# A change to a kernel

A Trainium2 kernel in raw Bass. Each change is traced through the code before it is run; then its result is given, and at the end why.

## The inputs

From the reference program:

~~~python
D_MODEL = 1024
BATCH = 1
SEQ = 1024
DEPTH = 1
DN_HEADS = 4
DN_DK = 128
DN_DV = 128
CONV_K = 4
CHUNK = 64
DSA_HEADS = 8
DSA_DH = 64
Q_RANK = 256
KV_RANK = 128
IDX_HEADS = 8
IDX_DIM = 64
TOPK_MAX = 256
Q_BLOCK = 128
NUM_BUCKETS = 32
MAX_DISTANCE = 128
MEM_LEN = 256
X_HEADS = 4
X_DH = D_MODEL // X_HEADS
D_FF = -(-8 * D_MODEL // (3 * 256)) * 256
EPS = 1e-6
DN_QK_W = DN_HEADS * DN_DK
DN_V_W = DN_HEADS * DN_DV
PROJ_SIZES = (DN_QK_W, DN_QK_W, DN_V_W, DN_V_W, DN_HEADS, DN_HEADS, Q_RANK, KV_RANK, IDX_DIM, IDX_HEADS)
PROJ_OUT = sum(PROJ_SIZES)
MIX_WIDTH = DN_V_W + DSA_HEADS * DSA_DH
DEPTH_2 = 2
D_MIX = D_MODEL
FOX_HEADS = 8
FOX_HEAD_DIM = 64
FOX_W = FOX_HEADS * FOX_HEAD_DIM
MLA_HEADS = 8
MLA_NOPE = 64
MLA_ROPE = 32
MLA_V = 64
MLA_W = MLA_HEADS * MLA_V
Q_LORA = 256
KV_LORA = 128
ROPE_THETA = 10000.0
IN_SIZES = (FOX_W, FOX_W, FOX_W, FOX_HEADS, FOX_W,
            Q_LORA, KV_LORA, MLA_ROPE, MLA_W)
_drawn_inputs = setup_inputs
def setup_inputs(seed=0):
    out = dict(first_inputs(seed))
    for name, value in second_inputs(seed + 1).items():
        if name != "x":
            out[name + "_2"] = value
    return out
def setup_inputs(seed=0):
    import zlib
    import numpy as np
    out = dict(_drawn_inputs(seed))
    spreads = {}
    factors = {'dn_norm_g': 6.552,
     'q_norm_g': 4.763,
     'kv_norm_g': 8.0,
     'kidx_ln_g': 4.658,
     'kidx_ln_b': 5.944,
     'g_xattn': 8.0,
     'g_mem': 8.0,
     'g_ffn': 4.178,
     'g_final': 3.095,
     'norm_g_2': 8.0,
     'b_ada_2': 5.47,
     'q_norm_g_2': 8.0,
     'w_uq_2': 2.744,
     'kv_norm_g_2': 8.0,
     'final_g_2': 2.782}
    for name, (base, spread) in spreads.items():
        noise = np.random.default_rng([zlib.crc32(name.encode()), seed]).standard_normal(out[name].shape)
        drawn = base * np.exp(spread * noise) if base else spread * noise
        out[name] = __import__('jax').numpy.asarray(drawn.astype(out[name].dtype))
    for name, factor in factors.items():
        out[name] = (out[name] * factor).astype(out[name].dtype)
    return out
~~~

## The kernel

This version passes the check below. Parts that the changes do not touch are left out, as marked.

~~~python
from contextlib import ExitStack, contextmanager
import numpy as np
import concourse.bass as bass
from concourse import mybir
F32 = mybir.dt.float32
F32R = mybir.dt.float32r
I32 = mybir.dt.int32
BF16 = mybir.dt.bfloat16
ALU = mybir.AluOpType
ACT = mybir.ActivationFunctionType
AX_X = mybir.AxisListType.X
ds = bass.ds
P = 128
BANK = 512
SEQ = 1024
D = 1024
KD = D // P
NT = SEQ // P
HALVES = SEQ // BANK
EPS = 1e-6
DN_HEADS, DN_DK = 4, 128
# ... lines 22 to 24 left out
PAIRS = H8 // 2
Q_RANK, KV_RANK = 256, 128
KQ = Q_RANK // P
# ... lines 28 to 59 left out
HANKEL = BAND + P
# ... lines 61 to 109 left out
class Stage:
# ... lines 111 to 114 left out
    def ps(self, name, shape):
        return self.scope.enter_context(self.nc.psum_tensor(self.nc.get_next_instruction_name() + name, shape, F32))
# ... lines 117 to 129 left out
def stage(nc):
    with ExitStack() as scope:
        st = Stage(nc, scope)
        yield st
        for numbers in number_ranges(st.sems):
            nc.gpsimd.sem_clear(numbers)
        nc.all_engine_barrier()
# ... lines 137 to 149 left out
    def __init__(self, st, nc, kt, dmas, ones, other=None, width=P, ahead=None):
        self.nc, self.kt, self.ones, self.made = nc, kt, ones, ahead is not None
# ... lines 152 to 168 left out
    def load(self, sp, i, b, cols, pieces, kt=None):
# ... lines 170 to 176 left out
    def split(self, pool, i, b, cols, kt=None):
# ... lines 178 to 191 left out
    def multiply(self, pe, i, b, cols, out, hi, lo, kt=None, norm=None):
        s, kt, nc = b % 2, kt or self.kt, self.nc
# ... lines 194 to 214 left out
def load_stage(nc, const, src, tiles, dst, small, row_sums):
    with stage(nc) as st:
        rows = [st.sb(f"rows{s}", [P, D]) for s in range(2)]
        tps = [st.ps(f"tps{s}", [P, KD, P]) for s in range(2)]
        unread = [st.sb(f"squares{s}", [P, D]) for s in range(2)]
        squared = st.two("squared")
        small_in, ident_in = st.sem("small_in"), st.sem("ident_in")
        row_in, turned, copied = st.two("row_in"), st.two("turned"), st.two("copied")
        with nc.Block() as block:
# ... lines 224 to 246 left out
            def _(act):
                for tile, at in small[1:]:
                    act.dma_start(tile, at).then_inc(small_in, 16)
                for i in range(tiles // 2):
                    for s in range(2):
# ... lines 252 to 255 left out
                        nc.scalar.activation(dst[:, :, ds((2 * i + s) * P, P)], tps[s][:, :, :], ACT.Copy).then_inc(copied[s], 1)
def keep_running(nc, n, out, stationary, moving):
    for _ in range(n):
        nc.tensor.matmul(out, stationary, moving, start=True, stop=True)
class InverseRoot:
    def __init__(self, st, nc, const, tiles, scale, diag, groups=1, psum=None):
        self.nc, self.const, self.tiles, self.scale, self.groups, self.slots = nc, const, tiles, scale, groups, len(diag)
        self.var, self.root, self.inv, self.fix = (st.sb(f"{n}_tok", [P, groups * tiles]) for n in ("var", "root", "inv", "fix"))
        self.diag = [d[:, 0:tiles * P].rearrange("p (t n) -> p t n", t=tiles) for d in diag]
        self.sums, self.wide = psum or (st.ps("token_sums", [P, groups * tiles])[:, :], [st.ps(f"spread{s}", [P, tiles * P])[:, :] for s in range(self.slots)])
        self.row_sums = None
        self.summed, self.scaled, self.rooted = st.sem("summed"), st.sem("scaled_sums"), st.sem("rooted")
        self.step, self.diag_ready, self.spread = st.sem("root_step"), st.sem("diag_ready"), st.sem("spread")
    def pe_sum(self, pe, g, squares):
        for t in range(self.tiles):
            at = g * self.tiles + t
            last = self.nc.tensor.matmul(self.sums[:, ds(at, 1)], squares[:, t * P:(t + 1) * P], self.const["c_ones"][:, 0:1], start=True, stop=True)
        last.then_inc(self.summed, 1)
    def act_root(self, act):
        act.wait_ge(self.scaled, 1)
        self.nc.scalar.activation(self.root[:, :], self.var[:, :], ACT.Sqrt).then_inc(self.rooted, 1)
    def dve_invert(self, dve):
        v = self.nc.vector
        if self.row_sums is None:
            dve.wait_ge(self.summed, self.groups)
        v.tensor_scalar(self.var[:, :], self.sums if self.row_sums is None else self.row_sums[:, :], self.scale, EPS, ALU.mult, ALU.add).then_inc(self.scaled, 1)
        self.dve_refine(dve)
# ... lines 283 to 290 left out
    def dve_diag(self, dve, g=0):
        wait(dve, self.spread, g - self.slots + 1)
        inv = self.inv[:, g * self.tiles:(g + 1) * self.tiles]
        self.nc.vector.tensor_tensor(self.diag[g % self.slots], tiled(self.const["c_ident"][:, :], self.tiles), bcast(inv, P), ALU.mult)\
            .then_inc(self.diag_ready, 1)
    def pe_spread(self, pe, g=0):
        pe.wait_ge(self.diag_ready, g + 1)
        diag, size = self.diag[g % self.slots].rearrange("p t n -> p (t n)"), self.tiles * P
        for at in range(0, size, BANK):
            part = slice(at, min(at + BANK, size))
            last = self.nc.tensor.matmul(self.wide[g % self.slots][:, part], self.const["c_ones"][:, :], diag[:, part], start=True, stop=True)
        last.then_inc(self.spread, 1)
class Normed:
    def __init__(self, st, nc, const, src, kt, n, gain, hi=None, lo=None, out=None, shift=None, scratch=None, psum=None, ssq=None, on_dve=False, row_sums=None):
        self.on_dve, self.ident = on_dve, const["c_ident"][:, :]
        self.nc, self.src, self.kt, self.gain, self.hi, self.lo, self.out, self.shift = nc, src, kt, gain, hi, lo, out, shift
        scratch = scratch or [st.sb(f"norm_scratch{s}", [P, n])[:, :] for s in range(5)]
        self.sq, self.ssq, self.normed, self.summed = scratch[0:2], scratch[2], scratch[0:4], ssq is not None or row_sums is not None
        if ssq is not None:
            self.ssq = ssq[:, :]
        self.ir = self.make_root(st, nc, const, n // P, 1.0 / (kt * P), [scratch[4]], psum and (psum[0], [psum[1]]))
        self.row_sums = self.ir.row_sums = row_sums
        self.squared, self.added = st.two("squared"), st.sem("added")
        self.scaled, self.rounded, self.split = st.sem("scaled"), st.sem("rounded"), st.two("split")
    def make_root(self, st, nc, const, tiles, scale, diag, psum):
        return InverseRoot(st, nc, const, tiles, scale, diag, psum=psum)
# ... lines 317 to 320 left out
    def act_squares(self, act):
        for k in range(0 if self.summed else self.kt):
            wait(act, self.added, k - 1)
            self.nc.scalar.activation(self.sq[k % 2], self.src[:, k, :], ACT.Square).then_inc(self.squared[k % 2], 1)
    def act_round(self, act, tiles=None):
        for k in tiles or range(self.kt if self.out is None else 0):
            act.wait_ge(self.scaled, k + 1)
            if self.shift is None:
                ins = self.nc.scalar.activation(self.hi[:, k, :], self.normed[k % 4], ACT.Copy)
            else:
                ins = self.nc.scalar.activation(self.hi[:, k, :], self.normed[k % 4], ACT.Identity, bias=self.shift[:, k:k + 1])
            ins.then_inc(self.rounded, 1)
    def act(self, act):
        self.act_squares(act)
        self.ir.act_root(act)
        self.act_round(act)
    def pe_sum(self, pe):
        if self.row_sums is not None:
            return
        if not self.summed:
            pe.wait_ge(self.added, self.kt)
        self.ir.pe_sum(pe, 0, self.ssq)
# ... lines 343 to 347 left out
    def dve_add(self, dve):
# ... lines 349 to 356 left out
    def dve_scale(self, dve):
# ... lines 358 to 370 left out
        for k in range(self.kt):
# ... lines 372 to 374 left out
            v.scalar_tensor_tensor(out=dst, in0=self.src[:, k, :], scalar=self.gain[:, k:k + 1], in1=self.ir.wide[0],
                                   op0=ALU.mult, op1=ALU.mult).then_inc(self.scaled, 1)
            rest(k - 1)
        rest(self.kt - 1)
    def dve(self, dve):
        self.dve_add(dve)
        self.ir.dve_invert(dve)
        self.ir.dve_diag(dve)
        self.dve_scale(dve)
    def pool(self, pool):
        for k in range(self.kt if self.out is None else 0):
            if self.on_pool(k):
                pool.wait_ge(self.rounded, k + 1)
                self.nc.gpsimd.tensor_tensor(self.lo[:, k, :], self.normed[k % 4], self.hi[:, k, :].bitcast(F32),
                                             ALU.subtract).then_inc(self.split[k % 2], 1)
class NormedTwice(Normed):
    def __init__(self, st, nc, const, src, kt, n, gain, hi, lo, shift, scratch, ssq, first_gain, ssq_gained):
        super().__init__(st, nc, const, src, kt, n, gain, hi=hi, lo=lo, shift=shift, scratch=scratch, ssq=ssq)
        self.const, self.ssq_gained, self.first_gain, self.second_gain = const, ssq_gained, first_gain, gain
# ... lines 394 to 398 left out
        return InverseRoot(st, nc, const, tiles, scale, diag, groups=2, psum=psum)
    def pe_sum(self, pe):
        self.ir.pe_sum(pe, 0, self.ssq_gained)
        self.ir.pe_sum(pe, 1, self.ssq)
    def dve(self, dve):
        v, ir, n = self.nc.vector, self.ir, self.ir.tiles
        v.tensor_tensor(self.gain[:, :], self.first_gain[:, :], self.second_gain, ALU.mult).then_inc(self.gains_set, 1)
        dve.wait_ge(ir.summed, 2)
        v.tensor_scalar(ir.var[:, n:], ir.sums[:, n:], ir.scale, EPS, ALU.mult, ALU.add).then_inc(self.vars_set, 1)
        v.tensor_scalar(ir.var[:, 0:n], ir.sums[:, 0:n], ir.scale, None, ALU.mult).then_inc(self.vars_set, 1)
        dve.wait_ge(self.vars_set, 2)
        v.scalar_tensor_tensor(out=ir.var[:, 0:n], in0=ir.var[:, n:], scalar=EPS, in1=ir.var[:, 0:n], op0=ALU.mult, op1=ALU.add).then_inc(ir.scaled, 1)
        ir.dve_refine(dve)
        ir.dve_diag(dve, 0)
        dve.wait_ge(self.gains_set, 1)
        self.dve_scale(dve)
    def dve_first_diag(self, dve):
        n = self.ir.tiles
# ... lines 417 to 419 left out
    def pe_first_spread(self, pe):
        pe.wait_ge(self.first_ready, 1)
        pe.wait_ge(self.scaled, self.kt)
        diag = self.first_diag.rearrange("p t n -> p (t n)")
        for at in range(0, SEQ, BANK):
            last = self.nc.tensor.matmul(self.ir.wide[0][:, at:at + BANK], self.const["c_ones"][:, :], diag[:, at:at + BANK], start=True, stop=True)
        last.then_inc(self.first_spread, 1)
    def dve_first(self, dve):
        dve.wait_ge(self.first_spread, 1)
# ... lines 429 to 472 stand in the diff
    return nc.vector.tensor_scalar(out, x, GRID_ROUND, GRID_ROUND, ALU.add, ALU.subtract)
class SquareSums:
    def __init__(self, st, nc, x_T, ssq, sq=None):
        self.nc, self.x_T, self.ssq = nc, x_T, ssq
        self.sq = sq or [st.sb(f"sum_sq{s}", [P, SEQ])[:, :] for s in range(2)]
        self.squared, self.added = st.two("sum_squared"), st.sem("sum_added")
    def act(self, act, i, b):
        wait(act, self.added, 2 * i + b - 1)
        self.nc.scalar.activation(self.sq[b], self.x_T[:, 2 * i + b, :], ACT.Square).then_inc(self.squared[b], 1)
    def dve(self, dve, i, b):
        dve.wait_ge(self.squared[b], i + 1)
        if isinstance(i, int) and i == b == 0:
            ins = self.nc.vector.tensor_copy(self.ssq[:, :], self.sq[b])
        else:
            wait(dve, self.added, 2 * i + b)
            ins = self.nc.vector.tensor_tensor(self.ssq[:, :], self.ssq[:, :], self.sq[b], ALU.add)
        ins.then_inc(self.added, 1)
def final_stage(nc, const, gain, x_T, ssq, out):
    with stage(nc) as st:
        rows = [st.sb(f"rows{s}", [P, D]) for s in range(2)]
        gain_row = st.sb("gain_row", [P, D])
        tps = [st.ps(f"tps{s}", [P, KD, P]) for s in range(2)]
        ir = InverseRoot(st, nc, const, NT, 1.0 / D, [])
        gain_in, turned, scaled, stored = st.sem("gain_in"), st.two("turned"), st.two("scaled"), st.two("stored")
        with nc.Block() as block:
            @block.tensor
            def _(pe):
                ir.pe_sum(pe, 0, ssq)
                for t in range(NT):
                    wait(pe, scaled[t % 2], t // 2)
                    for k in range(KD):
                        last = nc.tensor.transpose(tps[t % 2][:, k, :], x_T[:, k, t * P:(t + 1) * P], const["c_ident"][:, :])
                    last.then_inc(turned[t % 2], 1)
            @block.scalar
            def _(act):
                ir.act_root(act)
            @block.vector
            def _(dve):
# ... lines 511 to 513 left out
                for t in range(NT):
# ... lines 515 to 517 left out
                    nc.vector.scalar_tensor_tensor(out=rows[s][:, :], in0=tps[s][:, :, :].rearrange("p k n -> p (k n)"), scalar=ir.inv[:, t:t + 1],
                                                   in1=gain_row[:, :], op0=ALU.mult, op1=ALU.mult).then_inc(scaled[s], 1)
            @block.sync
            def _(sp):
                sp.dma_start(gain_row[:, :], gain.partition_broadcast(P)).then_inc(gain_in, 16)
                for t in range(NT):
                    s = t % 2
                    sp.wait_ge(scaled[s], t // 2 + 1)
# ... lines 526 to 528 left out
class MemoryNorm:
    def __init__(self, st, nc, const, src, gain, hi, lo):
        self.nc, self.const, self.src = nc, const, src
        self.rows = [st.sb(f"m_rows{s}", [P, D]) for s in range(MEM // P)]
        self.m_T = st.sb("m_T", [P, KD, MEM])
        self.tps, sums, wide = st.ps("m_tps", [P, KD, P]), st.ps("m_sums", [P, BANK]), st.ps("m_wide", [P, BANK])
        self.row_in, self.turned, self.copied = st.two("m_row_in"), st.sem("m_turned"), st.sem("m_copied")
# ... lines 536 to 550 left out
    def act(self, act, j):
        if j < 2:
            act.wait_ge(self.turned, j + 1)
            self.nc.scalar.activation(self.m_T[:, :, j * P:(j + 1) * P], self.tps[:, :, :], ACT.Copy).then_inc(self.copied, 1)
# ... lines 555 to 561 left out
    def dve(self, dve, j):
        if j == 2:
            self.norm.dve_add(dve)
        elif j == 4:
            self.norm.ir.dve_invert(dve)
            self.norm.ir.dve_diag(dve)
        elif j == 6:
            self.norm.dve_scale(dve)
def project_stage(nc, const, w, y_T, hi, lo, x_T, ssq, gate=None, saved=None, ahead=None, memory=None):
    with stage(nc) as st:
# ... lines 572 to 577 left out
        with nc.Block() as block:
# ... lines 579 to 588 left out
            def _(pool):
                for j in range(KD):
                    if j == 1 and ahead is not None:
                        pool.wait_ge(y_split.sem, KD - 2)
                    sw.split(pool, j // 2, j % 2, P)
# ... lines 594 to 613 left out
            def _(dve):
# ... lines 615 to 619 left out
                for j in range(KD):
                    dve.wait_ge(sw.used[j % 2], j // 2 + 1)
                    x_n, sums = x_T[:, j, :], acc[j % 2][:, :, :].rearrange("p h n -> p (h n)")
                    if gate is None:
                        nc.vector.tensor_tensor(x_n, x_n, sums, ALU.add).then_inc(added[j % 2], 1)
                    else:
                        nc.vector.scalar_tensor_tensor(out=x_n, in0=sums, scalar=gate[:, j:j + 1], in1=x_n, op0=ALU.mult, op1=ALU.add).then_inc(added[j % 2], 1)
# ... lines 627 to 638 left out
    def pool(self, pool):
        pool.wait_ge(self.loaded, 16)
        PIECE = 2 * P
        for n in range(KD * P // PIECE):
            part = slice(n * PIECE, (n + 1) * PIECE)
            self.nc.gpsimd.tensor_tensor(self.hi[:, part], self.raw[:, part], self.ones[:, 0:1].to_broadcast([P, PIECE]), ALU.mult).then_inc(self.rounded, 1)
            pool.wait_ge(self.rounded, n + 1)
            self.nc.gpsimd.tensor_tensor(self.lo[:, part], self.raw[:, part], self.hi[:, part].bitcast(F32), ALU.subtract)
# ... lines 647 to 792 left out
            def _(pe):
                norm.pe(pe, p_u[:, 0, :])
                for i in both_ends(pe, n_pairs):
                    gate_up(pe, i, 0)
                    gate_up(pe, i, 1)
                    down_mm(pe, i)
                keep_running(nc, 20, p_u[:, 0, :], hi[:, 0, 0:P], hi[:, 0, 0:BANK])
# ... lines 800 to 828 left out
        self.nc, self.dram, self.turns_T = nc, dram, turns_T
# ... lines 830 to 858 left out
    def act(self, act):
        R = slice(NOPE, QK)
        act.wait_ge(self.step, 8)
        self.nc.scalar.activation(self.sin[R, :], self.ang[R, :], ACT.Sin).then_inc(self.sines, 1)
        self.nc.scalar.activation(self.pos[R, :], self.ang[R, :], ACT.Sin, scale=0.5).then_inc(self.sines, 1)
class Modulation:
# ... lines 865 to 868 left out
        self.nc, self.dram, self.raw, self.c_row = nc, dram, raw, c_row
        self.mod, self.norm_gain, self.gain = mods
        self.w = dram["w_ada_2"].rearrange("l n k -> (l n) k")
        self.sums, self.part = st.sb("ada_sums", [P, LAYERS, self.TILES]), st.sb("ada_part", [P, self.SLOTS])
        self.bias = st.sb("ada_bias", [P, LAYERS, self.TILES])
        self.small_in, self.acted, self.gathered, self.biased = (st.sem(f"ada_{n}") for n in ("small_in", "acted", "gathered", "biased"))
        self.loaded, self.summed = ([st.sem(f"ada_{n}{s}") for s in range(self.SLOTS)] for n in ("loaded", "summed"))
# ... lines 876 to 879 left out
    def act(self, act):
        act.dma_start(self.c_row, self.dram["c_2"][0].partition_broadcast(P)).then_inc(self.small_in, 16)
        for layer in range(LAYERS):
            act.dma_start(self.bias[:, layer, :], self.dram["b_ada_2"][layer]).then_inc(self.small_in, 16)
            act.dma_start(self.norm_gain[:, layer, :], self.dram["norm_g_2"][layer]).then_inc(self.small_in, 16)
# ... lines 885 to 887 left out
    def dve(self, dve, turn, slots):
# ... lines 889 to 895 left out
        if slots[-1] == self.SLOTS - 1:
            for s in range(self.SLOTS):
                dve.wait_ge(self.summed[s], turn + 1)
            sums = self.sums[:, :, :].rearrange("p l n -> p (l n)")
# ... lines 900 to 907 left out
    def __init__(self, st, nc, const, heads, widths, dv, probs, probs_T, mask=None, sparse=None, grid=None, order=None, turned=False):
        self.nc, self.const, self.widths, self.dv, self.mask, self.sparse = nc, const, widths, dv, mask, sparse
        self.nt = len(widths)
        self.tiles = order or list(range(self.nt))
        self.n = n = heads * self.nt
        assert n % 4 == 0
        self.S = [st.ps(f"S{s}", [P, HALVES, BANK]) for s in range(2)]
# ... lines 915 to 917 left out
        self.neg_max, self.sums, self.inv = st.sb("neg_max", [P, 4]), st.sb("sums", [P, 4]), st.sb("inv", [P, 4])
        self.scores_ready, self.max_ready, self.probs_ready = st.two("scores_ready"), st.two("max_ready"), st.two("probs_ready")
        self.turned, self.summed, self.o_copied = st.two("probs_turned"), st.two("summed"), st.two("o_copied")
# ... lines 921 to 940 left out
        nc, before, after = self.nc, self.steps.before, self.steps.after
# ... lines 942 to 979 left out
        nc, before, after = self.nc, self.steps.before, self.steps.after
# ... lines 981 to 1059 left out
        nc, before, after = self.nc, self.steps.before, self.steps.after
# ... lines 1061 to 1085 left out
    def pool(self, pool, i):
        for u in range(self.n):
            s, head, t, w = self.unit(u)
            pool.wait_ge(self.on_grid[s], self.steps.after(i, u))
            self.nc.gpsimd.tensor_tensor(self.probs[u % self.depth][:, 0:w], self.probs[u % self.depth][:, 0:w], self.grid[u % self.depth][:, 0:w], ALU.subtract).then_inc(self.rest[s], 1)
# ... lines 1091 to 1099 left out
def blocks_stage(nc, const, hi, lo, blocks, save=None, norm=None):
# ... lines 1101 to 1108 left out
            def _(sp):
                for b, (cols, pieces, _) in enumerate(blocks):
                    sw.load(sp, 0, b, cols, pieces)
                if save is not None:
                    sp.dma_start(*save).then_inc(saved, 16)
                    sp.wait_ge(saved, 16)
            @block.gpsimd
            def _(pool):
                if norm:
                    pool.wait_ge(norm.ir.diag_ready, 1)
                for b, (cols, _, _) in enumerate(blocks):
                    sw.split(pool, 0, b, cols)
                    if norm and b == 0:
                        norm.pool(pool)
            @block.tensor
            def _(pe):
                if norm:
                    norm.pe(pe, acc[1][:, 0, :])
                for b, (cols, _, _) in enumerate(blocks):
                    wait(pe, copied[b % 2], copies.before(0, b))
                    sw.multiply(pe, 0, b, cols, [acc[b % 2][0:cols, h, :] for h in range(HALVES)], halves_of(hi), halves_of(lo),
                                norm=norm if b == 0 else None)
# ... lines 1131 to 1140 left out
            def _(dve):
                if norm:
                    norm.dve(dve)
# ... lines 1144 to 1153 left out
        turned = st.sb("turned_k", [QK, SEQ])
# ... lines 1155 to 1197 left out
            def _(act):
                norm.act(act)
                forget.act(act)
                for b in range(1, 1 + len(blocks)):
                    act.wait_ge(sw.used[b % 2], sw.steps.after(0, b))
                    nc.scalar.activation(y_T[:, b - 1, :], flat(acc[b % 2][:, :, :]), ACT.Silu).then_inc(gated[b % 2], 1)
# ... lines 1204 to 1222 left out
        self.nc, self.const, self.b_f, self.scratch, self.acc, self.used = nc, const, b_f, scratch, acc, used
# ... lines 1224 to 1232 left out
    def act(self, act):
        own, nc, z, t = Own(act, self.softplus), self.nc, self.z, self.t
        act.wait_ge(self.bias_in, 16)
        act.wait_ge(self.used, 1)
        own(nc.scalar.activation(z[:, :], self.acc[0:H8, :, :].rearrange("p h n -> p (h n)"), ACT.Identity, bias=self.bias[:, :]))
        own(nc.scalar.activation(t[:, :], z[:, :], ACT.Abs))
        own(nc.scalar.activation(t[:, :], t[:, :], ACT.Exp, scale=-1.0))
        own(nc.scalar.activation(t[:, :], t[:, :], ACT.Ln, bias=self.const["c_ones"][0:H8, 0:1]))
    def dve(self, dve):
        own, v, m, cum = Own(dve, self.running), self.nc.vector, self.m, self.cum
        dve.wait_ge(self.softplus, 4)
        own(v.tensor_scalar(m[:, :], self.z[:, :], 0.0, None, ALU.min))
        own(v.tensor_tensor(m[:, :], m[:, :], self.t[:, :], ALU.subtract))
        own(v.tensor_tensor_scan(cum[:, :], self.const["c_ones"][0:H8, 0:1].to_broadcast([H8, SEQ]), m[:, :], 0.0, ALU.mult, ALU.add))
class HalfBlocks:
    def __init__(self, st, nc, const, kt, pieces, slots=2, first=None):
# ... lines 1249 to 1286 left out
class PairedHeads:
    def __init__(self, st, nc, const, x_T, mask=None, against=None):
        self.nc, self.const, self.mask, self.against = nc, const, mask, against
        self.S = st.ps("S", [P, 2 * HALVES, BANK])
# ... lines 1291 to 1293 left out
        self.v_T, self.v_tok = x_T[:, 4, :], x_T[:, 5, :].rearrange("p (t n) -> p t n", n=P)
        self.probs_T = x_T[:, 6:8, :].rearrange("p a (t n) -> p (a t) n", n=2 * P)
        self.probs = [st.sb(f"probs{s}", [P, 2, SEQ]) for s in range(2)]
        self.neg_max, self.sums, self.inv = (st.sb(n, [P, 2, 2]) for n in ("neg_max", "sums", "inv"))
        self.scores_ready, self.masked, self.max_ready = st.sem("scores_ready"), st.sem("masked"), st.sem("max_ready")
        self.probs_ready, self.inverted, self.scaled = st.sem("probs_ready"), st.sem("inverted"), st.sem("scaled")
        self.turned, self.turned_out = st.sem("probs_turned"), st.sem("turned_out")
# ... lines 1301 to 1324 left out
        t, before, ident = u % NT, self.turns_before(u), self.const["c_ident"][:, :]
# ... lines 1326 to 1334 left out
        before = self.v_turns_before(i)
# ... lines 1336 to 1342 left out
        t, before = u % NT, self.turns_before(u)
# ... lines 1344 to 1355 left out
        t, before = u % NT, self.turns_before(u)
# ... lines 1357 to 1362 left out
        before = self.v_turns_before(i)
# ... lines 1364 to 1394 left out
    def dve_scale(self, dve, u):
        w, s = (u % NT + 1) * P, u % 2
        dve.wait_ge(self.probs_ready, 2 * (u + 1))
        self.nc.vector.reciprocal(self.inv[:, s, :], self.sums[:, s, :]).then_inc(self.inverted, 1)
        dve.wait_ge(self.inverted, u + 1)
        for h in range(2):
            probs = self.probs[s][:, h, 0:w]
            self.nc.vector.tensor_scalar(probs, probs, self.inv[:, s, h:h + 1], None, ALU.mult).then_inc(self.scaled, 1)
# ... lines 1403 to 1528 left out
            def _(pool):
                for n in range(len(columns)):
                    hb.split(pool, n, KD)
# ... lines 1532 to 1608 left out
def mla_stage(nc, const, dram, layer, q_hi, q_lo, kv_hi, kv_lo, key_rope, turns_T, y_T, x_T, next_w, ahead):
# ... lines 1610 to 1616 left out
    with stage(nc) as st:
# ... lines 1618 to 1641 left out
        with nc.Block() as block:
            @block.sync
            def _(sp):
                for n in range(4 * PAIRS):
                    hb.load(sp, n, depth(n % 4), pieces(n))
                next_block.sp(sp)
            @block.gpsimd
            def _(pool):
                for n in range(4 * PAIRS):
                    hb.split(pool, n, depth(n % 4))
                next_block.pool(pool)
# ... lines 1653 to 1701 left out
            def _(dve):
# ... lines 1703 to 1711 left out
                for u in range(PAIRS * NT):
# ... lines 1713 to 1716 left out
                    ph.dve_scale(dve, u)
# ... lines 1718 to 1720 left out
                ph.dve_gate(dve, 2 * PAIRS - 1, y_T[:, 2 * PAIRS - 1, BANK:])
TILE_AT = [P * t * (t + 1) // 2 for t in range(NT + 1)]
SELECT_FROM = TOPK // P
# ... lines 1724 to 1740 stand in the diff
        half = NT // 2
        keys = tok[:, :, 0:IDX_DIM]
        with nc.Block() as block:
            @block.sync
            def _(sp):
                sp.dma_start(g[:, :], dram["kidx_ln_g"]).then_inc(small_in, 16)
                sp.dma_start(b[:, :], dram["kidx_ln_b"]).then_inc(small_in, 16)
                sp.dma_start(table[:, :], dram["rel_bias"]).then_inc(table_in, 16)
                sp.dma_start(bucket[:, :], dram["c_bucket"]).then_inc(table_in, 16)
                sp.wait_ge(small_in, 32)
                sp.wait_ge(less, 3)
                sp.dma_start(bias_rows[0], rows_hi[:, :].bitcast(F32)).then_inc(stored, 16)
                sp.dma_start(bias_rows[1], rows_lo[:, :].bitcast(F32)).then_inc(stored, 16)
                sp.wait_ge(stored, 32)
            @block.tensor
            def _(pe):
                for s in range(2):
                    for t in range(half):
# ... lines 1759 to 1764 stand in the diff
                for t in range(NT):
                    last = nc.tensor.transpose(back[0:IDX_DIM, t // half, (t % half) * P:(t % half + 1) * P], xc[:, t, :], const["c_ident"][:, :])
                last.then_inc(returned, 1)
# ... lines 1768 to 1773 stand in the diff
                own(nc.vector.tensor_reduce(mean[:, :], keys, AX_X, ALU.add))
                own(nc.vector.tensor_scalar(mean[:, :], mean[:, :], 1.0 / IDX_DIM, None, ALU.mult))
                own(nc.vector.tensor_tensor(xc[:, :, :], keys, bcast(mean[:, :], IDX_DIM), ALU.subtract))
# ... lines 1777 to 1782 stand in the diff
                own(nc.vector.tensor_tensor(mean[:, :], mean[:, :], var[:, :], ALU.mult))
                own(nc.vector.tensor_scalar(mean[:, :], mean[:, :], -0.5, 1.5, ALU.mult, ALU.add))
                own(nc.vector.tensor_tensor(rstd[:, :], rstd[:, :], mean[:, :], ALU.mult))
                own(nc.vector.tensor_scalar(head_w[:, :, :], tok[:, :, M_WIX:MISC], H8 ** -0.5 * IDX_DIM ** -0.5, None, ALU.mult))
                own(nc.vector.tensor_copy(db_da[:, :, :], tok[:, :, M_DB:M_WIX]))
                own(nc.vector.tensor_tensor(xc[:, :, :], xc[:, :, :], bcast(rstd[:, :], IDX_DIM), ALU.mult))
                dve.wait_ge(looked_up, 1)
                less_far = Own(dve, less)
# ... lines 1791 to 1801 stand in the diff
                                         ACT.Identity, bias=b[:, :], scale=g[:, :])
def index_stage(nc, const, dram, q_hi, q_lo, key_T, head_w, mask, masks, hi, lo, y_T, v_T, gates, spare):
    tiles = range(SELECT_FROM, NT)
    width = [(t + 1) * P for t in tiles]
    NS = len(tiles)
    ON_ACT = [1, 3, 5]
    ON_DVE = [r for r in range(NS) if r not in ON_ACT]
    parts = [(t, at, min((t + 1) * P - at, BANK)) for t in tiles for at in range(0, (t + 1) * P, BANK)]
    units = [(n, t, at, w) for n in range(PAIRS) for t, at, w in parts]
    BITS = 31
    with stage(nc) as st:
        blocks = [(C_DQ, y_T[:, DN_HEADS:, :], ACT.Copy), (C_DK, y_T[:, 0:DN_HEADS, :], ACT.Copy), (C_DV, v_T, ACT.Copy), (C_DZ, gates, ACT.Silu)]
# ... lines 1814 to 1823 left out
        relu = [v_T[:, s, :].rearrange("p (h n) -> p h n", h=2) for s in range(4)]
        junk = [spare.bitcast(BF16)[:, s * SEQ:(s + 1) * SEQ] for s in range(2)]
        running = key_T
        acc = [st.ps(f"proj{s}", [P, HALVES, BANK]) for s in range(2)]
        S = [st.ps(f"S{s}", [P, HALVES, BANK]) for s in range(2)]
# ... lines 1829 to 1840 left out
            def _(sp):
                sp.dma_start(qw[0], cols_of(dram["w_qidx"][0], 0, PAIRS * P)).then_inc(w_in, 16)
                sp.wait_ge(w_split, 1)
                for i in peeled(sp, DN_HEADS):
                    for b, (col, _, _) in enumerate(blocks):
                        dw.load(sp, i, b, P, [(0, P, cols_of(dram["w_in"][0], col + i * P, P))])
            @block.gpsimd
            def _(pool):
                for i in peeled(pool, DN_HEADS):
                    for b in range(len(blocks)):
                        if b == 1 and isinstance(i, int):
                            pool.wait_ge(q_used, PAIRS)
                        dw.split(pool, i, b, P)
# ... lines 1854 to 2003 left out
def sparse_stage(nc, const, dram, q_hi, q_lo, c_T, c_tok, mask, spare, rows, out):
# ... lines 2005 to 2007 left out
    with stage(nc) as st:
# ... lines 2009 to 2014 left out
        qd, lat = spare[:, 0:SEQ], spare[:, SEQ:SEQ + BANK]
# ... lines 2016 to 2019 left out
        top, neg, sums, inv = (st.sb(n, [P, 4]) for n in ("top", "neg", "sums", "inv"))
        S = [st.ps(f"S{s}", [P, HALVES, BANK]) for s in range(2)]
        PT = [st.ps(f"PT{s}", [P, BANK]) for s in range(2)]
        O, aux = st.ps("O", [P, GROUP, P]), st.ps("aux", [P, BANK])
        small_in, w_in, latent_in, band_in = st.sem("small_in"), st.sem("w_in"), st.two("latent_in"), st.sem("band_in")
# ... lines 2025 to 2028 left out
        turned, copied, inverted, o_done, o_out = st.sem("turned"), st.two("copied"), st.sem("inverted"), st.sem("o_done"), st.sem("o_out")
# ... lines 2030 to 2295 left out
def delta_inputs_stage(nc, const, dram, raw, q_T, k_T, v_T, db_da, beta, decay):
    Q, K, V = range(3)
    with stage(nc) as st:
# ... lines 2299 to 2304 left out
        ir = InverseRoot(st, nc, const, NT, 1.0, diag, groups=2 * DN_HEADS)
        small_in, convolved, silu_done, squared, tap_done = (st.sem(n) for n in ("small_in", "convolved", "silu_done", "squared", "tap_done"))
        gate_a, gate_v = st.sem("gate_a"), st.sem("gate_v")
        with nc.Block() as block:
            @block.tensor
            def _(pe):
                for h in peeled(pe, DN_HEADS):
                    for b in (Q, K):
                        pe.wait_ge(squared, 2 * h + b + 1)
                        ir.pe_sum(pe, 2 * h + b, sq[b])
                for g in range(2 * DN_HEADS):
                    ir.pe_spread(pe, g)
# ... lines 2317 to 2338 left out
            def _(dve):
# ... lines 2340 to 2342 left out
                for h in peeled(dve, DN_HEADS):
                    for b in (Q, K, V):
                        tap = lambda back: taps[:, CONV_K - 1 - back, ds(DN_HEADS * b + h, 1)]
                        src, sums = raw[b][:, h, :], conv[b]
# ... lines 2347 to 2377 left out
        both = lambda n: [big(f"{n}{s}") for s in range(2)]
# ... lines 2379 to 2408 left out
            def _(sp):
                for dst, src in ((upper[:, :], "c_upper"), (causal_t[:, :], "c_causal_t"), (low0[:, :], "c_low0"), (low_t[:, :, :], "c_low_t")):
                    sp.dma_start(dst, dram[src]).then_inc(table_in, 16)
# ... lines 2412 to 2770 left out
        ir = InverseRoot(st, nc, const, NT, 1.0 / DN_DK, diag, groups=DN_HEADS)
# ... lines 2772 to 2774 left out
            def _(sp):
                sp.dma_start(gain[:, :], dram["dn_norm_g"]).then_inc(gain_in, 16)
            @block.scalar
            def _(act):
                for h in range(DN_HEADS):
                    wait(act, ir.summed, h - 1)
                    nc.scalar.activation(sq[h % 2][:, :], o_T[:, h, :], ACT.Square).then_inc(squared, 1)
                ir.act_root(act)
                for h in range(DN_HEADS):
                    nc.scalar.activation(y_T[:, DN_HEADS + h, :], sparse_T[:, h, :], ACT.Copy)
            @block.tensor
            def _(pe):
                for h in range(DN_HEADS):
                    pe.wait_ge(squared, h + 1)
                    ir.pe_sum(pe, h, sq[h % 2])
                for h in range(DN_HEADS):
                    ir.pe_spread(pe, h)
# ... lines 2792 to 2805 left out
def cross_stage(nc, const, w_q, w_kv, hi, lo, m_hi, m_lo, y_T, norm, next_w, ahead):
# ... lines 2807 to 2814 left out
    with stage(nc) as st:
# ... lines 2816 to 2820 left out
        top, neg, sums, inv = (st.sb(n, [P, 2, 2]) for n in ("top", "neg", "sums", "inv"))
        acc = [st.ps(f"acc{s}", [P, BANK]) for s in range(2)]
        S, PT, O, VT = st.ps("S", [P, 2, BANK]), st.ps("PT", [P, NM, WIDE]), st.ps("O", [P, KX, WIDE]), st.ps("VT", [P, BANK])
# ... lines 2824 to 2829 left out
        turned, copied, o_done, o_out = st.sem("turned"), st.sem("copied"), st.sem("o_done"), st.sem("o_out")
# ... lines 2831 to 2843 left out
        with nc.Block() as block:
# ... lines 2845 to 3004 left out
            def _(dve):
# ... lines 3006 to 3018 left out
                def divide(u):
                    s, o = u % 3, u % 2
                    dve.wait_ge(exp_done, u + 1)
                    for t in range(2):
                        v.scalar_tensor_tensor(out=probs[s][:, t, :], in0=probs[s][:, t, :], scalar=1.0, in1=grid[s][:, t, :],
                                               op0=ALU.mult, op1=ALU.mult, accum_out=sums[:, o, t:t + 1]).then_inc(product, 1)
                    dve.wait_ge(product, 2 * (u + 1))
                    v.reciprocal(inv[:, o, :], sums[:, o, :]).then_inc(inverted, 1)
# ... lines 3027 to 3033 left out
def first_block(nc, dram, const, gains, x_T, y_T, ssq, row_sums):
    with nc.sbuf_tensor("cq_hi", [P, KQ, SEQ], F32R) as q_hi, nc.sbuf_tensor("cq_lo", [P, KQ, SEQ], F32R) as q_lo:
# ... lines 3036 to 3038 left out
        with nc.sbuf_tensor("y_hi", [P, KD, SEQ], F32R) as hi, nc.sbuf_tensor("y_lo", [P, KD, SEQ], F32R) as lo:
            project_stage(nc, const, dram["w_out"][0], y_T, hi, lo, x_T, ssq, saved=saved, memory=memory)
        first_cross(nc, dram, const, gains, x_T, y_T, m_hi, m_lo, ssq)
def first_mix(nc, dram, const, gains, x_T, y_T, q_hi, q_lo, row_sums):
    with ExitStack() as ctx:
        sb = lambda n, s, dt=F32: ctx.enter_context(nc.sbuf_tensor(n, s, dt))
        saved = nc.dram_tensor("saved_x", (P, KD, SEQ), F32, kind="Internal").ap()
        bias_rows = nc.dram_tensor("bias_rows", (2, H8, HANKEL), F32, kind="Internal").ap()
        w = dram["w_in"][0]
        v_T, gates = sb("v_T", [P, DN_HEADS, SEQ]), sb("dn_gates", [P, DN_HEADS, SEQ])
        head_w, db_da = sb("head_w", [P, NT, H8]), sb("db_da", [P, NT, 2 * DN_HEADS])
# ... lines 3050 to 3052 left out
        mask, c_T, c_tok, key_T = (flat_x[:, a:b] for a, b in ((0, at), (at, at + SEQ), (at + SEQ, at + 2 * SEQ), (at + 2 * SEQ, at + 3 * SEQ)))
        chosen = lambda t: flat_x.bitcast(BF16)[:, 2 * MASK_AT[t]:2 * MASK_AT[t] + (t + 1) * P]
        c_spare, c_tok = c_tok, c_tok.rearrange("p (t n) -> p t n", n=P)
        lat = y_T[:, PAIRS:, :]
        with nc.sbuf_tensor("h_hi", [P, KD, SEQ], F32R) as hi, nc.sbuf_tensor("h_lo", [P, KD, SEQ], F32R) as lo:
            blocks_stage(nc, const, hi, lo, [
                (P, [(0, P, cols_of(w, C_CQ, P))], [(0, P, lat[:, 0, :])]),
                (P, [(0, P, cols_of(w, C_CQ + P, P))], [(0, P, lat[:, 1, :])]),
                (P, [(0, P, cols_of(w, C_CKV, P))], [(0, P, lat[:, 2, :])]),
                (MISC, [(0, IDX_DIM, cols_of(w, C_KIX, IDX_DIM)), (M_DB, 2 * DN_HEADS, cols_of(w, C_DB, 2 * DN_HEADS)),
# ... lines 3063 to 3073 stand in the diff
        q_T, k_T = x_T[:, 0:DN_HEADS, :], x_T[:, DN_HEADS:, :]
        delta_inputs_stage(nc, const, dram, (y_T[:, DN_HEADS:, :], y_T[:, 0:DN_HEADS, :], v_T), q_T, k_T, v_T, db_da, beta, decay)
        delta_stage(nc, const, dram, q_T, k_T, v_T, beta, decay)
        delta_out_stage(nc, const, dram, q_T, gates, sparse_T, y_T)
    return saved
def first_cross(nc, dram, const, gains, x_T, y_T, m_hi, m_lo, ssq):
    spare_y = [y_T[:, s, :] for s in range(5)]
    with nc.sbuf_tensor("ahead_hi", [P, KD * P], F32R) as ahead_hi, nc.sbuf_tensor("ahead_lo", [P, KD * P], F32R) as ahead_lo:
        ahead = ahead_hi[:, :], ahead_lo[:, :]
        with nc.sbuf_tensor("hx_hi", [P, KD, SEQ], F32R) as hi, nc.sbuf_tensor("hx_lo", [P, KD, SEQ], F32R) as lo:
            cross_stage(nc, const, dram["w_xq"][0], dram["w_xkv"][0], hi, lo, m_hi, m_lo, y_T,
                        dict(src=x_T, kt=KD, n=SEQ, gain=gains["g_xattn"], scratch=spare_y, ssq=ssq), dram["w_xo"][0], ahead)
        with nc.sbuf_tensor("yx_hi", [P, KD, SEQ], F32R) as hi, nc.sbuf_tensor("yx_lo", [P, KD, SEQ], F32R) as lo:
            project_stage(nc, const, dram["w_xo"][0], y_T, hi, lo, x_T, ssq, ahead=ahead)
def first_ffn(nc, dram, const, gains, x_T, y_T, mods, turns_T, ssq, ssq_gained):
    with nc.sbuf_tensor("hf_hi", [P, KD, SEQ], F32R) as hi, nc.sbuf_tensor("hf_lo", [P, KD, SEQ], F32R) as lo:
        ffn_stage(nc, const, dram["w_gate"][0], dram["w_up"][0], dram["w_down"][0], hi, lo, x_T,
                  dict(src=x_T, kt=KD, n=SEQ, gain=gains["g_ffn"], scratch=[y_T[:, s, :] for s in range(5)], ssq=ssq),
                  dram, mods, y_T, turns_T, gains["g_final"], ssq, ssq_gained)
def second_block(nc, dram, const, gains, x_T, y_T, mods, lat_gains, turns_T, ssq, ssq_gained):
    with ExitStack() as ctx:
        scratch = nc.dram_tensor("forget_rows", (H8, SEQ), F32, kind="Internal").ap()
        saved = nc.dram_tensor("saved_x2", (P, KD, SEQ), F32, kind="Internal").ap()
        for layer in range(LAYERS):
# ... lines 3098 to 3100 left out
            with nc.sbuf_tensor(f"h2_hi{layer}", [P, KD, SEQ], F32R) as h2_hi:
                lat_hi, lat_lo, ahead = h2_hi[:, 0:KQ + 1, :], h2_hi[:, KQ + 1:2 * (KQ + 1), :], (h2_hi[:, KD - 2, :], h2_hi[:, KD - 1, :])
                with nc.sbuf_tensor(f"lat{layer}", [P, KQ + 3, SEQ], F32) as lat:
                    norm = dict(src=x_T, kt=KD, n=SEQ, gain=gain, shift=mod, scratch=[lat[:, s, :] for s in range(KQ + 3)], ssq=ssq)
                    with nc.sbuf_tensor(f"h2_lo{layer}", [P, KD, SEQ], F32R) as lo, nc.sbuf_tensor(f"v_hi{layer}", [P, KD, P], F32R) as v_hi, \
                            nc.sbuf_tensor(f"v_lo{layer}", [P, KD, P], F32R) as v_lo:
# ... lines 3107 to 3111 left out
                with nc.sbuf_tensor(f"y2_hi{layer}", [P, KD, SEQ], F32R) as hi, nc.sbuf_tensor(f"y2_lo{layer}", [P, KD, SEQ], F32R) as lo:
# ... lines 3113 to 3116 left out
        x_T, y_T = sb("x_T", [P, KD, SEQ]), sb("y_T", [P, KD, SEQ])
# ... lines 3118 to 3153 left out
~~~

## The check

Each version is built for the chip and then run in the instruction-level simulator with its race detector on. The run must end, and the outputs must be finite and agree with the reference within bounds. A version can fail by a data race, a semaphore race, a deadlock, NaN or inf, wrong values, a read of memory that it has not written, or a refusal by the build. The simulator fills memory that was never written with NaN and refuses most reads of bytes that still belong to an earlier tile.

## Change 1, to the kernel above

~~~diff
--- before.py
+++ after.py
@@ -429,44 +429,6 @@
         for k in range(self.kt):
             x = self.src[:, k, :]
             self.nc.vector.scalar_tensor_tensor(out=x, in0=x, scalar=self.first_gain[:, k:k + 1], in1=self.ir.wide[0], op0=ALU.mult, op1=ALU.mult).then_inc(self.first_done, 1)
-def norm_stage(nc, const, norms, ssq_out=None):
-    with stage(nc) as st:
-        norms = [Normed(st, nc, const, **n) for n in norms]
-        tiles = [(k // 2, k % 2) for k in range(norms[0].kt)] if ssq_out is not None else []
-        sums = SquareSums(st, nc, norms[0].out, ssq_out) if tiles else None
-        with nc.Block() as block:
-            @block.scalar
-            def _(act):
-                for n in norms:
-                    n.act_squares(act)
-                for n in norms:
-                    n.ir.act_root(act)
-                for n in norms:
-                    n.act_round(act)
-                for i, b in tiles:
-                    act.wait_ge(norms[0].scaled, 2 * i + b + 1)
-                    sums.act(act, i, b)
-            @block.vector
-            def _(dve):
-                for n in norms:
-                    n.dve_add(dve)
-                for n in norms:
-                    n.ir.dve_invert(dve)
-                    n.ir.dve_diag(dve)
-                for n in norms:
-                    n.dve_scale(dve)
-                for i, b in tiles:
-                    sums.dve(dve, i, b)
-            @block.gpsimd
-            def _(pool):
-                for n in norms:
-                    n.pool(pool)
-            @block.tensor
-            def _(pe):
-                for n in norms:
-                    n.pe_sum(pe)
-                for n in norms:
-                    n.ir.pe_spread(pe)
 GRID = 0.25
 GRID_ROUND = 1.5 * 2.0 ** 23 * GRID
 def to_grid(nc, out, x):
@@ -1724,17 +1686,18 @@
 UNUSED_AT = TILE_AT[NT] + 3 * SEQ
 MASK_AT = [UNUSED_AT, UNUSED_AT + P // 2, UNUSED_AT + 3 * P // 2, TILE_AT[0], 2 * P, TILE_AT[3], TILE_AT[4], TILE_AT[5]]
 MASK_END = MASK_AT[NT - 1] + NT * P // 2
-def key_index_stage(nc, const, dram, misc_T, key_T, head_w, db_da, bias_rows):
+def latents_stage(nc, const, dram, norms, misc_T, key_T, head_w, db_da, bias_rows):
     with stage(nc) as st:
         tok = st.sb("tok", [P, NT, MISC])
         xc, sq = st.sb("xc", [P, NT, IDX_DIM]), st.sb("sq", [P, NT, IDX_DIM])
         mean, var, rstd = st.sb("mean", [P, NT]), st.sb("var", [P, NT]), st.sb("rstd", [P, NT])
         g, b = st.sb("g", [IDX_DIM, 1]), st.sb("b", [IDX_DIM, 1])
-        tps = [st.ps(f"tps{s}", [P, BANK]) for s in range(2)]
-        back = st.ps("back", [P, HALVES, BANK])
+        back, norm_sums = st.ps("turned", [P, HALVES, BANK]), st.ps("norm_sums", [P, BANK])
+        tps = [back[:, s, :] for s in range(2)]
         table, bucket, rows = st.sb("table", [NUM_BUCKETS, H8]), st.sb("bucket", [NUM_BUCKETS, HANKEL]), st.sb("rows", [H8, HANKEL])
         rows_hi, rows_lo = (st.sb(n, [H8, HANKEL], F32R) for n in ("rows_hi", "rows_lo"))
         p_rows = st.ps("p_rows", [P, BANK])
+        norms = [Normed(st, nc, const, psum=(sums[:, 0:NT], st.ps(f"norm_wide{i}", [P, SEQ])[:, :]), **n) for i, (n, sums) in enumerate(zip(norms, (p_rows, norm_sums)))]
         table_in, looked_up, less, stored = st.sem("table_in"), st.sem("looked_up"), st.sem("less"), st.sem("stored")
         small_in, turned, copied = st.sem("small_in"), st.sem("turned"), st.sem("copied")
         normed, rooted, returned = st.sem("normed"), st.sem("rooted"), st.sem("returned")
@@ -1759,6 +1722,10 @@
                         at = (half * s + t) * P
                         last = nc.tensor.transpose(tps[s][:, t * MISC:(t + 1) * MISC], misc_T[0:MISC, at:at + P], const["c_ident"][0:MISC, 0:MISC])
                     last.then_inc(turned, 1)
+                for n in norms:
+                    n.pe_sum(pe)
+                for n in norms:
+                    n.ir.pe_spread(pe)
                 pe.wait_ge(table_in, 32)
                 nc.tensor.matmul(p_rows[0:H8, 0:HANKEL], table[:, :], bucket[:, :], start=True, stop=True).then_inc(looked_up, 1)
                 pe.wait_ge(normed, 14)
@@ -1768,6 +1735,8 @@
             @block.vector
             def _(dve):
                 own, copy = Own(dve, normed), Own(dve, copied)
+                for n in norms:
+                    n.dve_add(dve)
                 for s in range(2):
                     dve.wait_ge(turned, s + 1)
                     copy(nc.vector.tensor_copy(tok[:, half * s:half * (s + 1), :].rearrange("p t n -> p (t n)"), tps[s][:, 0:half * MISC]))
@@ -1777,6 +1746,9 @@
                 own(nc.vector.tensor_tensor(sq[:, :, :], xc[:, :, :], xc[:, :, :], ALU.mult))
                 own(nc.vector.tensor_reduce(var[:, :], sq[:, :, :], AX_X, ALU.add))
                 own(nc.vector.tensor_scalar(var[:, :], var[:, :], 1.0 / IDX_DIM, EPS, ALU.mult, ALU.add))
+                for n in norms:
+                    n.ir.dve_invert(dve)
+                    n.ir.dve_diag(dve)
                 dve.wait_ge(rooted, 1)
                 own(nc.vector.reciprocal(rstd[:, :], rstd[:, :]))
                 own(nc.vector.tensor_tensor(mean[:, :], rstd[:, :], rstd[:, :], ALU.mult))
@@ -1791,11 +1763,23 @@
                 less_far(nc.vector.tensor_scalar(rows[:, :], p_rows[0:H8, 0:HANKEL], p_rows[0:H8, 0:1], None, ALU.subtract))
                 less_far(nc.vector.tensor_copy(rows_hi[:, :], rows[:, :]))
                 less_far(nc.vector.tensor_tensor(rows_lo[:, :], rows[:, :], rows_hi[:, :].bitcast(F32), ALU.subtract))
+                for n in norms:
+                    n.dve_scale(dve)
+            @block.gpsimd
+            def _(pool):
+                for n in norms:
+                    n.pool(pool)
             @block.scalar
             def _(act):
-                act.wait_ge(small_in, 32)
+                for n in norms:
+                    n.act_squares(act)
                 act.wait_ge(normed, 6)
                 nc.scalar.activation(rstd[:, :], var[:, :], ACT.Sqrt).then_inc(rooted, 1)
+                for n in norms:
+                    n.ir.act_root(act)
+                for n in norms:
+                    n.act_round(act)
+                act.wait_ge(small_in, 32)
                 act.wait_ge(returned, 1)
                 for h in range(2):
                     nc.scalar.activation(key_T[h * IDX_DIM:(h + 1) * IDX_DIM, :], back[0:IDX_DIM, :, :].rearrange("p h n -> p (h n)"),
@@ -3063,11 +3047,10 @@
                         (M_WIX, H8, cols_of(w, C_WIX, H8))], [(0, MISC, lat[0:MISC, 3, :])]),
             ], save=(saved, x_T[:, :, :]), norm=dict(src=x_T, kt=KD, n=SEQ, gain=gains["g_mix"], row_sums=row_sums,
                                                      scratch=[y_T[:, s, :] for s in range(4)] + [v_T[:, 0, :]]))
-            norm_stage(nc, const, [
+            latents_stage(nc, const, dram, [
                 dict(src=lat[:, 0:KQ, :], kt=KQ, n=SEQ, gain=gains["q_norm_g"], hi=q_hi, lo=q_lo, scratch=[y_T[:, s, :] for s in range(4)] + [v_T[:, 0, :]]),
                 dict(src=lat[:, KQ:KQ + 1, :], kt=1, n=SEQ, gain=gains["kv_norm_g"], out=c_T.unsqueeze(1),
-                     scratch=[x_T[:, s, :] for s in (0, 1, 2, 3, KD - 1)])])
-            key_index_stage(nc, const, dram, lat[:, 3, :], key_T, head_w, db_da, bias_rows)
+                     scratch=[x_T[:, s, :] for s in range(4)] + [v_T[:, 1, :]])], lat[:, 3, :], key_T, head_w, db_da, bias_rows)
             index_stage(nc, const, dram, q_hi, q_lo, key_T, head_w, mask, chosen, hi, lo, y_T, v_T, gates, c_spare)
         sparse_T = sb("sparse_T", [P, PAIRS, SEQ])
         sparse_stage(nc, const, dram, q_hi, q_lo, c_T, c_tok, chosen, flat_x[:, MASK_END:at], bias_rows, sparse_T)
~~~

### Trace

1. Hunks in order.
 - `norm_stage` is deleted.
 - `key_index_stage` becomes `latents_stage` with a `norms` argument. `back` is now the tensor named "turned" (2 banks), and `tps` are its two halves. `norm_sums` (1 bank) is added, and each `Normed` gets a 2-bank `norm_wide{i}`, with sums in `p_rows[:, 0:8]` or `norm_sums[:, 0:8]`.
 - PE: `pe_sum` and `pe_spread` for both norms go between the first transposes and the table matmul.
 - DVE: `dve_add` goes first, `dve_invert`/`dve_diag` after the variance, `dve_scale` last.
 - Pool: a new block. ACT: squares first, roots and rounding after the key root, and the `small_in` wait moves down.
 - Caller: one call. The kv scratch becomes `x_T` 0..3 plus `v_T[:, 1, :]`.

2. PSUM space. "turned" is [P, 2, 512], 2 banks; `norm_sums` 1; `p_rows` 1; `norm_wide0` and `norm_wide1` are [P, 1024] fp32, 4 KiB or 2 banks each. The sum is 2+1+1+4 = 8, exactly the eight banks the Trainium skill's PSUM page gives. Because `psum` is passed, `psum or (...)` allocates nothing further. It fits with no spare.

3. Shapes. `psum and (psum[0], [psum[1]])` gives `sums` = [P, 8] and `wide[0]` = [P, 1024]. `pe_sum` writes columns 0..7 for `tiles` = 8, groups = 1. `pe_spread` writes 0:512 and 512:1024, one bank each. All are legal fp32 outputs. The SBUF growth is eight [P, 8] vectors, since scratch is passed in; small.

4. Are the shared `back`/`tps` banks overwritten while still needed? MISC = 64+8+8 = 80, so the first transposes fill columns 0..319 of bank s. DVE copies bank 0 after `turned` 1 and bank 1 after `turned` 2. The return transposes wait on `pe.wait_ge(normed, 14)`. Counting `own` calls: reduce 1, mean scale 2, xc 3, sq 4, var reduce 5, var 6, reciprocal 7, square 8, times var 9, affine 10, rstd 11, head_w 12, db_da 13, xc 14. The fourteenth depends on the `tok` copies of both halves, and DVE takes them in queue order before. While PE fills bank 1, DVE reads bank 0 only. ACT reads `back` after `returned` 1, and PE writes nothing later. Ordered.

5. Does the table matmul overwrite `p_rows` columns 0..7 before norm 0 has read its sums? PE order is `pe_sum` n0, `pe_sum` n1, `pe_spread` n0, `pe_spread` n1, table matmul. `pe_spread` holds `pe.wait_ge(self.diag_ready, g + 1)`. DVE raises it in `dve_diag`, after `dve_invert`, whose `tensor_scalar` reads the sums and raises `scaled`; ACT's root waits on that and `dve_refine` follows. The `inv` used by the diagonal descends from that root, so the read is complete. Meanwhile PE's n1 sums are in a different bank. The table matmul then has `start=True`, so nothing accumulates on the old sums. The two writers are both TensorE, and the PSUM page says its matmuls complete in program order. Closed by `diag_ready`.

6. Bank conflicts during scaling. `dve_scale` reads `norm_wide0` and `norm_wide1`; PE's only later writes are `p_rows` and `back`. DVE's `p_rows` reads of the table matmul's result follow `looked_up` 1. ACT reads `back` alone. No engine pair shares a bank without a semaphore.

7. Deadlock, first part. ACT: n0 squares k=0, k=1 with `wait(act, self.added, k - 1)`, at most 0; n1 has one square. DVE starts with `dve_add` for n0 (2 tiles) and n1 (1 tile), fed by those squares. PE transposes wait for nothing, then `added` 2 and `added` 1 release both sums. The body of `dve_add` is left out, but it was driven by the same squares before.

8. Deadlock, middle. ACT waits `normed` 6, which DVE reaches without ACT's root. ACT takes `rstd`, then `act_root` n0 waits for `scaled` of its root. DVE after 6 does invert n0 (`summed` 1 has come), refine on ACT's root, diag, then n1 likewise. ACT's order n0, n1 matches. DVE then finds `rooted` 1 already given. The `own` count is untouched by the norms, since those use their own semaphores.

9. Deadlock, last part. PE runs both spreads after both diagonals, waits `table_in` 32 from SP, issues `looked_up`, and waits `normed` 14, reached before DVE's `looked_up` wait. DVE makes `less` 1..3, then `dve_scale`. ACT's `act_round` waits n0 `scaled` 1 and 2, Pool waits `rounded` 1 and DVE `rounded` 2. With kt=2 and four `normed` slots no slot is reused. Afterwards ACT waits `small_in` 32 and `returned` 1, neither depending on ACT's rounding. SP waits `less` 3, also earlier. No cycle.

10. Does the moved `small_in` wait leave an early read of `g` or `b`? Only the final Identity activations name `scale=g` and `bias=b`; the wait still precedes them on the same queue. Closed.

11. Scratch overlap. TILE_AT[8] = 128*8*9/2 = 4608 and UNUSED_AT = 4608+3072 = 7680, consistent with three 1024-wide slices after the mask: c_T 4608..5631, c_tok 5632..6655, key_T 6656..7679. The definition of `at` is left out, but these constants fit. The old diagonal in `x_T` 7 spans 7168..8191 and would meet `key_T` now that both are in one stage; the new one is in `v_T[:, 1, :]`. kv scratch `x_T` 0..3 is 0..4095, below c_T. n0 uses `y_T` 0..3 and `v_T` 0; sources and `misc_T` are `y_T` 4..7. All disjoint. The DRAM save of `x_T` was waited by `sp.wait_ge(saved, 16)` in the previous stage, which ends with a barrier.

12. Pool's new subtract reads `normed[k]` and `hi` after `rounded` k+1; DVE reads of the same bytes do no harm. It touches SBUF only, legal for GpSimd. kv has `out`, so Pool and `act_round` loop zero times for it.

13. Names. Two norms in one stage already repeated their semaphore and buffer names in the passing kernel; `st.ps` prefixes an instruction name. "rooted" and "scaled" are separate objects. Whether a left-out line still calls `norm_stage` cannot be seen; the only printed caller is replaced.

14. Weighing: the riskiest new access is the table matmul on norm 0's sums in `p_rows`, closed by `pe.wait_ge(self.diag_ready, g + 1)`; next is `key_T` against the kv diagonal, closed by the move to `v_T[:, 1, :]`. No fault was found, so a pass is forecast, with the unseen helper bodies as the remaining risk.

Verdict before the run: it passes the check (chance of passing: 90 in 100).

### Result

The version passed the check. It also gave the right result on a Trainium2 chip.

## Why change 1 passed

A near version failed with a data race:

~~~text
PsumBankConflict: PSUM bank conflict (core 0): DVE READ(I-629norm_sums) and the earlier PE WRITE(I-629norm_sums) both use PSUM bank 2, partitions 0-31, and nothing orders them: the earlier instruction is PE instruction #288 and engine DVE is only synchronized with PE instructions through #280.
Prior Instruction I-721 :  PE Matmult out=[dt.float32@I-629norm_sums_set+15:[[512, 128], [1, 1]]] in=[dt.float32@c_ones_set:[[128, 128], [1, 1]], dt.float32@x_T_set+2944:[[8192, 128], [1, 128]]] start_tensor_calc=True stop_tensor_calc=True tile_size=(128, 128) tile_position=(0, 0)  update:S[I-653summed]++1
[cut]
~~~

From that version to this one:

~~~diff
--- before.py
+++ after.py
@@ -1695,8 +1695,8 @@
         back, norm_sums = st.ps("turned", [P, HALVES, BANK]), st.ps("norm_sums", [P, BANK])
         tps = [back[:, s, :] for s in range(2)]
-        norms = [Normed(st, nc, const, psum=(norm_sums[:, i * NT:(i + 1) * NT], st.ps(f"norm_wide{i}", [P, SEQ])[:, :]), **n) for i, n in enumerate(norms)]
         table, bucket, rows = st.sb("table", [NUM_BUCKETS, H8]), st.sb("bucket", [NUM_BUCKETS, HANKEL]), st.sb("rows", [H8, HANKEL])
         rows_hi, rows_lo = (st.sb(n, [H8, HANKEL], F32R) for n in ("rows_hi", "rows_lo"))
         p_rows = st.ps("p_rows", [P, BANK])
+        norms = [Normed(st, nc, const, psum=(sums[:, 0:NT], st.ps(f"norm_wide{i}", [P, SEQ])[:, :]), **n) for i, (n, sums) in enumerate(zip(norms, (p_rows, norm_sums)))]
         table_in, looked_up, less, stored = st.sem("table_in"), st.sem("looked_up"), st.sem("less"), st.sem("stored")
         small_in, turned, copied = st.sem("small_in"), st.sem("turned"), st.sem("copied")
~~~

The easiest place to break is the first norm's read of its token sums while PE is already forming the second norm's. PE runs `n.pe_sum(pe)` for both norms in a row. Before reading norm 0's sums, DVE's `dve_invert` waits only for norm 0's own `summed`, so nothing orders that read with norm 1's eight sum matmuls.

The line that keeps it right is `zip(norms, (p_rows, norm_sums))`, which puts the two sets of sums in different banks. The near version sliced both from one bank, `norm_sums[:, i * NT:(i + 1) * NT]`. Its message names a DVE read and PE's write at `norm_sums_set+15`, the last of norm 1's columns 8 to 15. The columns are disjoint, but the bank is the same. The Trainium skill's PSUM page gives the rule: guard by bank × quadrant, not by address. It measured disjoint-column collisions between engines on the chip.

Using `p_rows` is safe because the table matmul follows `n.ir.pe_spread(pe)`. Its `pe.wait_ge(self.diag_ready, g + 1)` comes after DVE has read the sums. Norm 1's read waits for its own `summed`, and nothing writes `norm_sums` afterwards.

The trace in hindsight. Step 5 decided it: the clause "PE's n1 sums are in a different bank" is the fact that separates this version from the near one, and the `diag_ready` chain closes the reuse of `p_rows`. Step 14 ranks the table matmul first and leaves out the overlap of norm 1's sums with DVE's first read, which is where the near version broke. Recounted: 2+1+1+4 banks, fourteen `own` increments, and `key_T` at 6656 to 7679. Step 7 rests on the left-out body of `dve_add`, and step 13 leaves open whether an unseen caller of `norm_stage` remains. The pass settles both for the path that was run.

To carry over. When stages are merged so that PE produces several results in a row while DVE consumes the first, check that the later results lie in another PSUM bank or quadrant than the one being read, that the read waits for all of them, or that PE waits for the read before it writes them; disjoint columns do not help.
